# A change to a kernel

A Trainium2 kernel in raw Bass. Each change is traced through the code before it is run; then its result is given, and at the end why.

## The inputs

From the reference program:

~~~python
D_MODEL = 1024
BATCH = 1
SEQ = 2048
DEPTH = 1
CHUNK = 64
HEAD_DIM = 64
N_HEADS_A = 8
KV_A = 2
GROUP_A = N_HEADS_A // KV_A
WINDOW = 128
WINDOW_CHUNKS = WINDOW // CHUNK
N_HEADS_B = 8
Q_BLOCK = 128
WIDTH_A = N_HEADS_A * HEAD_DIM
WIDTH_B = N_HEADS_B * HEAD_DIM
MIX_WIDTH = WIDTH_A + WIDTH_B
D_FF = ((8 * D_MODEL + 3 * 256 - 1) // (3 * 256)) * 256
SPLITS = (WIDTH_A, KV_A * HEAD_DIM, KV_A * HEAD_DIM, WIDTH_B, WIDTH_B, WIDTH_B, N_HEADS_B)
IN_COLS = sum(SPLITS)
EPS = 1e-6
ATTN_SCALE = HEAD_DIM ** -0.5
NEG_INF = -1e30
kernel_name = 'hybrid_swa_sink_fox_adaln_block'
_drawn_inputs = setup_inputs
def setup_inputs(seed: int = 0) -> dict:
    key = jax.random.key(seed)
    ks = jax.random.split(key, 16)
    nrm = jax.random.normal
    D = D_MODEL
    return {
        'x': nrm(ks[0], (BATCH, SEQ, D), jnp.float32),
        'c': nrm(ks[1], (BATCH, D), jnp.float32),
        'w_ada': nrm(ks[2], (DEPTH, D, 6 * D), jnp.float32) * D ** -0.5,
        'b_ada': 0.02 * nrm(ks[3], (DEPTH, 6 * D), jnp.float32),
        'g_norm_mix': 1.0 + 0.02 * nrm(ks[4], (DEPTH, D), jnp.float32),
        'w_in': nrm(ks[5], (DEPTH, D, IN_COLS), jnp.float32) * D ** -0.5,
        'b_forget': jax.random.uniform(ks[6], (DEPTH, N_HEADS_B), jnp.float32, 1.0, 4.0),
        'sinks': 0.5 * nrm(ks[7], (DEPTH, N_HEADS_A), jnp.float32),
        'g_grp_a': 1.0 + 0.02 * nrm(ks[8], (DEPTH, WIDTH_A), jnp.float32),
        'g_grp_b': 1.0 + 0.02 * nrm(ks[9], (DEPTH, WIDTH_B), jnp.float32),
        'w_out': nrm(ks[10], (DEPTH, MIX_WIDTH, D), jnp.float32) * MIX_WIDTH ** -0.5,
        'g_norm_ffn': 1.0 + 0.02 * nrm(ks[11], (DEPTH, D), jnp.float32),
        'w_gate_up': nrm(ks[12], (DEPTH, D, 2 * D_FF), jnp.float32) * D ** -0.5,
        'w_down': nrm(ks[13], (DEPTH, D_FF, D), jnp.float32) * D_FF ** -0.5,
        'g_final': 1.0 + 0.02 * nrm(ks[14], (D,), jnp.float32),
    }
def setup_inputs(seed=0):
    import zlib
    import numpy as np
    out = dict(_drawn_inputs(seed))
    spreads = {}
    factors = {'g_norm_mix': 4.794,
     'sinks': 8.0,
     'g_grp_a': 7.115,
     'g_grp_b': 7.728,
     'g_norm_ffn': 4.846,
     'g_final': 2.917}
    for name, (base, spread) in spreads.items():
        noise = np.random.default_rng([zlib.crc32(name.encode()), seed]).standard_normal(out[name].shape)
        drawn = base * np.exp(spread * noise) if base else spread * noise
        out[name] = __import__('jax').numpy.asarray(drawn.astype(out[name].dtype))
    for name, factor in factors.items():
        out[name] = (out[name] * factor).astype(out[name].dtype)
    return out
~~~

## The kernel

This version passes the check below. Parts that the changes do not touch are left out, as marked.

~~~python
from contextlib import ExitStack
import concourse.bass as bass
from concourse import mybir
from concourse.alu_op_type import AluOpType as ALU
F32 = mybir.dt.float32
F32R = mybir.dt.float32r
ACT = mybir.ActivationFunctionType
AXX = mybir.AxisListType.X
P = 128
D = 1024
S = 2048
HD = 64
HA, KVA, HB = 8, 2, 8
GA = HA // KVA
WA, WB = HA * HD, HB * HD
DFF = 2816
EPS = 1e-6
START = 128
# ... lines 19 to 22 left out
RT = S // P
RG = 512
NRG = S // RG
TPG = RG // P
FT = DFF // P
QA0, KA0, VA0 = 0, WA, WA + KVA * HD
QB0 = VA0 + KVA * HD
KB0, VB0, FG0 = QB0 + WB, QB0 + 2 * WB, QB0 + 3 * WB
IN_COLS = FG0 + HB
PT = FG0 // P
# ... lines 33 to 35 left out
class Core:
    def __init__(self, nc, stack):
        self.nc, self.stack, self.stage_sems = nc, stack, []
# ... lines 39 to 44 left out
    def sbuf(self, name, shape, dt=F32, stack=None):
        return (stack or self.stack).enter_context(self.nc.sbuf_tensor(name, shape, dt))
    def banks(self, name, n, stack):
        return [stack.enter_context(self.nc.psum_tensor(f"{name}{i}", [P, RG], F32)) for i in range(n)]
    def sem(self, name):
        self.stage_sems.append(self.nc.alloc_semaphore(name=name))
# ... lines 51 to 66 left out
def f32(ap):
    return ap.bitcast(F32)
def stage_modulation(k, c, w_ada, vectors, ident_in, ones_in):
    nc = k.nc
    CH, SL = 12, 4
    with ExitStack() as st:
# ... lines 73 to 76 left out
        w = [k.sbuf(f"w_ada{s}", [P, DT, RG], stack=st) for s in range(SL)]
        row = k.sbuf("mod_row", [1, CH * RG], stack=st)
# ... lines 79 to 89 left out
        with nc.Block() as block:
            @block.sync
            def _(sp):
# ... lines 93 to 98 left out
                with sp.Fori(0, CH // SL) as i:
                    for s in range(SL):
                        sp.wait_ge(prod[s], START + i)
                        sp.dma_start(w[s][:, :, :], w_view[:, :, bass.ds((i * SL + s) * RG, RG)]).then_inc(w_in[s], 16)
# ... lines 103 to 107 left out
            def _(pe):
# ... lines 109 to 121 left out
                for j in range(48):
                    last = nc.tensor.matmul(small[1][:, j:j + 1], row[0:1, j * P:(j + 1) * P], k.ident[0:1, 0:1],
# ... lines 124 to 126 left out
            def _(dve):
# ... lines 128 to 131 left out
                with dve.Fori(0, CH // SL) as i:
                    for s in range(SL):
                        dve.wait_ge(prod[s], START + i + 1)
                        nc.vector.tensor_copy(row[0:1, bass.ds((i * SL + s) * RG, RG)], acc[s][0:1, :]).then_inc(row_ready[s], 1)
# ... lines 136 to 142 left out
def stage_input_norm(k, x, eps, h_hi, h_lo, stack):
    nc = k.nc
    NS = 2 * TPG
    with ExitStack() as st:
# ... lines 147 to 151 left out
        h = [k.sbuf(f"h_f32{s}", [P, RG], stack=st) for s in range(2)]
# ... lines 153 to 155 left out
        tr_done, h_ready, hi_ready, lo_ready = (k.sem("n_" + n) for n in ("t", "h", "hi", "lo"))
        x_rows = x.rearrange("o (t p) d -> (o t) p d", p=P)
        start_counts(k)
        with nc.Block() as block:
            @block.sync
            def _(sp):
                with sp.Fori(0, NRG // 2) as i:
                    for s in range(NS):
                        sp.wait_ge(tr_done, START + i * 2 * DT)
                        sp.dma_start(xs[s][:, :], x_rows[bass.ds(i * NS + s, 1), :, :].rearrange("o p d -> p (o d)"))\
                          .then_inc(x_in[s], 16)
            @block.scalar
            def _(act):
                with act.Fori(0, NRG // 2) as i:
                    for r in range(2):
# ... lines 171 to 177 left out
                        g = slice(r * TPG, (r + 1) * TPG)
# ... lines 179 to 200 left out
            def _(dve):
                with dve.Fori(0, NRG // 2) as i:
                    for r in range(2):
                        g = slice(r * TPG, (r + 1) * TPG)
# ... lines 205 to 210 left out
                        rows = bass.ds((i * 2 + r) * RG, RG)
                        for t in range(DT):
                            n = r * DT + t
                            dve.wait_ge(h_ready, START + i * 2 * DT + n + 1)
                            nc.vector.tensor_copy(h_hi[:, t, rows], h[n % 2][:, :]).then_inc(hi_ready, 1)
                            dve.wait_ge(hi_ready, START + i * 2 * DT + n + 1)
                            nc.vector.tensor_sub(h_lo[:, t, rows], h[n % 2][:, :], f32(h_hi[:, t, rows]))\
# ... lines 218 to 222 left out
def stage_projection(k, w_in, b_forget, h_hi, h_lo, proj, nf_dram):
    nc = k.nc
    with ExitStack() as st:
# ... lines 226 to 232 left out
        out = [k.sbuf(f"proj_out{s}", [P, S], stack=st) for s in range(2)]
        acc = [k.banks(f"proj_acc{s}_", NRG, st) for s in range(2)]
        logit, soft = out[0][0:HB, :], out[1][0:HB, :]
        one = k.sbuf("one_f", [HB, S], stack=st)
# ... lines 237 to 242 left out
        with nc.Block() as block:
            @block.sync
            def _(sp):
# ... lines 246 to 248 left out
                with sp.Fori(0, PT // 2) as i:
                    for s in range(2):
                        sp.wait_ge(w_lo[s], START + i)
                        sp.dma_start(raw[s][:, :, :], w_view[:, :, bass.ds((i * 2 + s) * P, P)]).then_inc(w_ld[s], 16)
            @block.tensor
            def _(pe):
                pe.wait_ge(f_split, START + 2)
                for r in range(NRG):
                    for t in range(DT):
                        a = slice(r * RG, (r + 1) * RG)
# ... lines 259 to 261 left out
                with pe.Fori(0, PT // 2) as i:
                    for s in range(2):
# ... lines 264 to 267 left out
                        for r in range(NRG):
                            a = slice(r * RG, (r + 1) * RG)
# ... lines 270 to 274 left out
            def _(act):
                act.wait_ge(f_in, START + 32)
                for r in range(NRG):
                    act.wait_ge(f_acc, START + r + 1)
                    nc.scalar.activation(logit[:, r * RG:(r + 1) * RG], acc[1][r][0:HB, :], ACT.Identity,
# ... lines 280 to 289 left out
                with act.Fori(0, PT // 2) as i:
                    for s in range(2):
                        act.wait_ge(saved[s], START + i * 16)
                        for r in range(NRG):
                            act.wait_ge(done[s], START + i * NRG + r + 1)
                            nc.scalar.activation(out[s][:, r * RG:(r + 1) * RG], acc[s][r][:, :], ACT.Copy)\
                              .then_inc(copied[s], 1)
                        act.wait_ge(copied[s], START + (i + 1) * NRG)
                        act.dma_start(proj[bass.ds((i * 2 + s) * P, P), :], out[s][:, :]).then_inc(saved[s], 16)
# ... lines 299 to 321 left out
                with dve.Fori(1, PT // 2) as i:
                    for s in range(2):
                        split(i, s)
def stage_attention_b(k, proj, nf_dram, mask_in, y):
    nc = k.nc
    NP = HB // 2
    units = [(hh, g) for hh in range(2) for g in (3, 2, 1, 0)]
    NU, UH = len(units), len(units) // 2
# ... lines 330 to 340 stand in the diff
        k_lo = [k.sbuf(f"bk_lo{s}", [P, S], F32R, stack=st) for s in range(2)]
        v_st = [k.sbuf(f"bv{s}", [P, RT, P], F32R, stack=st) for s in range(2)]
        nf = [k.sbuf(f"b_nf{s}", [P, S], stack=st) for s in range(2)]
        pf = [k.sbuf(f"b_pf{s}", [P, RT], stack=st) for s in range(2)]
        bias = [k.sbuf(f"b_bias{s}", [P, S], stack=st) for s in range(2)]
        mask = k.sbuf("b_mask", [P, P], stack=st)
        prob = [[k.sbuf(f"b_p{s}_{t}", [P, S], stack=st) for t in range(TPG)] for s in range(2)]
        mx = k.sbuf("b_mx", [P, TPG], stack=st)
        m8 = k.sbuf("b_m8", [P, 2], stack=st)
# ... lines 350 to 357 stand in the diff
        y_out = k.sbuf("b_y_out", [P, RT, 2 * HD], stack=st)
        sc = k.banks("b_sc", SB, st)
        tp = k.banks("b_tp", TB, st)
        oacc = k.banks("b_oacc", 1, st)[0]
        yt = k.banks("b_yt", 1, st)[0]
        vt = k.banks("b_vt", 1, st)[0]
        names = ("mask_in", "sc_done", "sc_used", "bias_row", "bias_ready", "mx", "neg_m", "exp", "tp_done",
                 "hi_ready", "lo_ready", "o_done", "ot_ready", "yt_done", "half", "ysum", "y_ready", "rden")
        (mask_ld, sc_done, sc_used, bias_row, bias_ready, mx_ready, neg_ready, exp_done, tp_done, hi_ready, lo_ready,
# ... lines 367 to 370 left out
        names = ("qk_in", "v_in", "qk_hi", "qk_ready", "pf", "vt_done", "v_hi", "v_lo")
        qk_ld, v_ld, qk_hi, qk_ready, pf_ready, vt_done, v_hi, v_lo = (k.sem("b_" + n) for n in names)
        def tiles_to(u):
            return K0[u + 1] if u >= 0 else K0[u + 1 + NU] - NK
        def turn(i, prepare, step, end):
            for u in range(NU):
                for m in range(n_tiles[u]):
                    step(i, u, m)
                    if u % UH == 1 and 1 <= m < 1 + PIECES:
                        hh = 1 - u // UH
                        prepare(i * 2 + (1 if hh else 2), hh, m - 1, i * NK + (0 if hh else K0[UH]),
                                i * NT + (0 if hh else UH * TPG), i + (1 if hh else 2))
            end(i)
        def share(u, m):
            if not u:
                return range(0)
            lag = 1 if n_tiles[u] == TPG else 2
            n, of = n_tiles[u - 1], n_tiles[u] - lag
            return range(max(0, m - lag) * n // of, max(0, m + 1 - lag) * n // of)
        start_counts(k)
        with nc.Block() as block:
# ... lines 392 to 402 stand in the diff
                    sp.dma_start(nf[hh][:, :], nf_dram[bass.ds(h, 1), :].to_broadcast([P, S])).then_inc(nf_ld[hh], 16)
                sp.dma_start(mask[:, :], mask_in).then_inc(mask_ld, 16)
                load(0, 0, 0, 0)
                with sp.Fori(0, NP) as i:
                    load(i * 2 + 1, i * 2 + 1, 1, i * NT)
                    load((i * 2 + 2) % HB, i * 2 + 2, 0, i * NT + UH * TPG)
            @block.gpsimd
            def _(pool):
                pool.wait_ge(mask_ld, START + 16)
                with pool.Fori(0, NP) as i:
                    for u, (hh, g) in enumerate(units):
                        if u % UH == 0:
                            pool.wait_ge(nf_ld[hh], START + (i + 1) * 16)
                            pool.wait_ge(pf_ready, START + i * 2 + hh + 1)
                        for t in range(TPG):
                            n, q = u * TPG + t, g * TPG + t
                            ub, tb = (n - 2) // TPG, (n - 2) % TPG
                            c = tiles_to(ub - 1) + (tb + 1) * (units[ub][1] + 1)
                            wait_apart(pool, passed[0], sc_used, START + i * NK + c)
                            b = bias[n % 2]
                            nc.gpsimd.tensor_scalar(b[:, 0:(q + 1) * P], nf[hh][:, 0:(q + 1) * P], 1.0, pf[hh][:, q:q + 1],
                                                    ALU.mult, ALU.add).then_inc(bias_row, 1)
                            pool.wait_ge(bias_row, START + i * NT + n + 1)
                            nc.gpsimd.tensor_tensor(b[:, q * P:(q + 1) * P], b[:, q * P:(q + 1) * P], mask[:, :], ALU.add)\
                              .then_inc(bias_ready, 1)
# ... lines 428 to 434 stand in the diff
                    wait_apart(pe, passed[2], v_lo, START + m * 2 + b)
                    for j in range(8):
                        last = nc.tensor.transpose(vt[:, j * HD:(j + 1) * HD], v_in[:, (b * 8 + j) * P:(b * 8 + j + 1) * P],
                                                   k.ident[0:HD, 0:HD])
                    last.then_inc(vt_done, 1)
                def scores(i, u, m):
                    hh, g = units[u]
                    t, c = m // (g + 1), m % (g + 1)
                    q, n = g * TPG + t, K0[u] + m
                    if u % UH == 0 and m == 0:
                        pe.wait_ge(qk_ready, START + i * 4 + hh * 2 + 2)
                    w = RG if c < g else (t + 1) * P
                    pe.wait_ge(sc_used, START + i * NK + (n - SB + 1 if n >= SB else 0))
                    a, b = slice(q * P, (q + 1) * P), slice(c * RG, c * RG + w)
                    nc.tensor.matmul(sc[n % SB][:, 0:w], q_st[hh][:, a], k_hi[hh][:, b], start=True, stop=False)
                    nc.tensor.matmul(sc[n % SB][:, 0:w], q_st[hh][:, a], k_lo[hh][:, b], start=False, stop=True)\
                      .then_inc(sc_done, 1)
                def transposes(i, u, j):
                    g, n = units[u][1], K0[u] + j
                    if j == 0:
                        pe.wait_ge(exp_done, START + i * NT + (u + 1) * TPG)
                    pe.wait_ge(lo_ready, START + i * NK + n - TB + 1)
                    for t in range(max(0, j - g * TPG), TPG):
                        last = nc.tensor.transpose(tp[n % TB][:, t * P:(t + 1) * P],
                                                   prob[u % 2][t][:, j * P:(j + 1) * P], k.ident[:, :])
                    last.then_inc(tp_done, 1)
                def products(i, u, j):
                    hh, g = units[u]
                    n = K0[u] + j
                    c0 = max(0, j - g * TPG) * P
                    if j == 0:
                        pe.wait_ge(ot_ready, START + i * NU + u)
# ... lines 467 to 474 stand in the diff
                    pe.wait_ge(sum_ready, START + i * NU + u)
# ... lines 476 to 496 stand in the diff
                with pe.Fori(0, NP) as i:
                    turn(i, prepare, step, end)
# ... lines 499 to 505 stand in the diff
                    act.wait_ge(o_done, START + tiles)
                    nc.scalar.activation(v_st[hh][:, b * 8:(b + 1) * 8, 0:HD],
                                         vt[:, :].rearrange("p (j d) -> p j d", d=HD), ACT.Copy).then_inc(v_hi, 1)
                def exps(i, n):
                    u, t = n // TPG, n % TPG
                    w = (units[u][1] * TPG + t + 1) * P
                    if t == 0:
                        act.wait_ge(rden_ready, START + i * NU + u - 1)
                    act.wait_ge(neg_ready, START + i * NT + n + 1)
                    nc.scalar.activation(prob[u % 2][t][:, 0:w], prob[u % 2][t][:, 0:w], ACT.Exp,
                                         bias=neg_m[:, n % 2:n % 2 + 1], scale=SCALE,
                                         accum_out=den[:, u % 2, t:t + 1]).then_inc(exp_done, 1)
                def part(i, u, js):
                    g = units[u][1]
                    for j in js:
                        n = K0[u] + j
# ... lines 522 to 528 stand in the diff
                    nc.scalar.activation(ot[:, :], oacc[:, :], ACT.Copy).then_inc(ot_ready, 1)
                def finish(i, u):
                    act.wait_ge(yt_done, START + i * NU + u + 1)
                    act.wait_ge(sum_ready, START + i * NU + u)
                    nc.scalar.activation(y_half[:, :, :], yt[:, :].rearrange("p (t c) -> p t c", c=P)[:, :, HD:P],
# ... lines 534 to 551 stand in the diff
                    act.dma_start(y[:, bass.ds(WA + i * P, P)].rearrange("(t p) c -> p t c", p=P), y_out[:, :, :])\
                       .then_inc(y_saved, 16)
                for piece in range(PIECES):
                    prepare(0, 0, piece, 0, 0, 1)
                with act.Fori(0, NP) as i:
                    turn(i, prepare, step, end)
                act.wait_ge(y_saved, START + NP * 16)
# ... lines 559 to 577 stand in the diff
                                                -1.0, None, ALU.mult).then_inc(pf_ready, 1)
                    if b >= 0:
                        dve.wait_ge(v_hi, START + m * 2 + b + 1)
                        v = v_st[hh][:, b * 8:(b + 1) * 8, :]
                        nc.vector.tensor_sub(v[:, :, HD:P], vt[:, :].rearrange("p (j d) -> p j d", d=HD),
                                             f32(v[:, :, 0:HD])).then_inc(v_lo, 1)
                def logits(i, u, m):
                    g = units[u][1]
                    t, c = m // (g + 1), m % (g + 1)
                    n, x = u * TPG + t, K0[u] + m
                    if c == 0:
                        dve.wait_ge(bias_ready, START + i * NT + n + 1)
                    if m == 0:
                        dve.wait_ge(tp_done, START + i * NK + tiles_to(u - 2))
                    w = RG if c < g else (t + 1) * P
                    cols = slice(c * RG, c * RG + w)
                    wait_apart(dve, passed[1], sc_done, START + i * NK + x + 1)
                    nc.vector.tensor_tensor_reduce(out=prob[u % 2][t][:, cols], in0=sc[x % SB][:, 0:w],
                                                   in1=bias[n % 2][:, cols], scale=1.0, scalar=INV_SCALE * NEG,
                                                   op0=ALU.add, op1=ALU.max, accum_out=mx[:, c:c + 1]).then_inc(sc_used, 1)
                    if c == g:
                        dve.wait_ge(sc_used, START + i * NK + x + 1)
                        nc.vector.reduce_max(m8[:, n % 2:n % 2 + 1], mx[:, 0:g + 1], AXX).then_inc(mx_ready, 1)
                        dve.wait_ge(mx_ready, START + i * NT + n + 1)
                        dve.wait_ge(exp_done, START + i * NT + n - 1)
                        nc.vector.tensor_scalar(neg_m[:, n % 2:n % 2 + 1], m8[:, n % 2:n % 2 + 1], -SCALE, None,
                                                ALU.mult).then_inc(neg_ready, 1)
                def part(i, u, js):
                    g = units[u][1]
                    for j in js:
# ... lines 608 to 614 stand in the diff
                    dve.wait_ge(y_ready, START + i * NU + u)
                    nc.vector.reciprocal(rden[:, :], den[:, u % 2, :]).then_inc(rden_ready, 1)
                def finish(i, u):
                    hh, g = units[u]
                    dve.wait_ge(half_ready, START + i * NU + u + 1)
                    nc.vector.tensor_add(y_sum[:, :, :], yt[:, :].rearrange("p (t c) -> p t c", c=P)[:, :, 0:HD],
                                         y_half[:, :, :]).then_inc(sum_ready, 1)
                    dve.wait_ge(sum_ready, START + i * NU + u + 1)
                    dve.wait_ge(rden_ready, START + i * NU + u + 1)
                    if u == 0:
                        dve.wait_ge(y_saved, START + i * 16)
# ... lines 626 to 643 stand in the diff
                with dve.Fori(0, NP) as i:
                    turn(i, prepare, step, end)
def stage_attention_a(k, proj, band_in, sinks, y):
    nc = k.nc
    with ExitStack() as st:
        q_in = k.sbuf("aq_in", [P, GA, S], stack=st)
        q_st = k.sbuf("aq", [P, GA, S], F32R, stack=st)
        k_in = k.sbuf("ak_in", [P, S], stack=st)
        k_hi = k.sbuf("ak_hi", [P, S], F32R, stack=st)
        k_lo = k.sbuf("ak_lo", [P, S], F32R, stack=st)
        v_in = k.sbuf("av_in", [HD, S], stack=st)
        v_st = k.sbuf("av", [P, RT, P], F32R, stack=st)
# ... lines 656 to 666 left out
        pt_hi = [k.sbuf(f"a_pt_hi{s}", [P, RG], F32R, stack=st) for s in range(2)]
        pt_lo = [k.sbuf(f"a_pt_lo{s}", [P, RG], F32R, stack=st) for s in range(2)]
        ot = k.sbuf("a_ot", [P, RG], stack=st)
# ... lines 670 to 673 left out
        tp = k.banks("a_tp", 2, st)
        oacc = k.banks("a_oacc", 1, st)[0]
        yt = k.banks("a_yt", 1, st)[0]
        vt = k.banks("a_vt", 2, st)
        qk_ld, v_ld, band_ld, qk_hi, qk_ready = (k.sem("a_" + n) for n in ("qk_in", "v_in", "band_in", "qk_hi", "qk_ready"))
        vt_done, v_hi, v_lo, zeroed = (k.sem("a_" + n) for n in ("vt_done", "v_hi", "v_lo", "zeroed"))
        names = ("sc_done", "logits", "mx", "m", "neg_m", "exp", "sink_e", "den", "rden", "tp_done",
                 "hi_ready", "lo_ready", "o_done", "ot_ready", "yt_done", "half", "ysum", "y_ready")
        (sc_done, logits, mx_ready, m_ready, neg_ready, exp_done, sink_done, den_ready, rden_ready, tp_done,
         hi_ready, lo_ready, o_done, ot_ready, yt_done, half_ready, sum_ready, y_ready) = (k.sem("a_" + n) for n in names)
# ... lines 684 to 689 left out
        with nc.Block() as block:
            @block.sync
            def _(sp):
                with sp.Fori(0, KVA) as i:
                    sp.wait_ge(qk_ready, START + i * 2)
                    for half in range(2):
                        rows = slice(half * HD, (half + 1) * HD)
                        sp.dma_start(k_in[rows, :], proj[bass.ds(KA0 + i * HD, HD), :]).then_inc(qk_ld, 16)
                        sp.dma_start(q_in[rows, :, :], proj[bass.ds(QA0 + i * GA * HD, GA * HD), :]
                                     .rearrange("(g d) s -> d g s", d=HD)).then_inc(qk_ld, 16)
                    sp.wait_ge(vt_done, START + i * 2)
                    sp.dma_start(v_in[:, :], proj[bass.ds(VA0 + i * HD, HD), :]).then_inc(v_ld, 16)
                    sp.wait_ge(logits, START + i * RT)
                    sp.wait_ge(sink_done, START + i * RT)
                    sp.dma_start(band[:, :, :], band_in[bass.ds(i, 1), :, :, :].rearrange("o p g c -> p (o g) c"))\
                      .then_inc(band_ld, 16)
                    sp.dma_start(sink[:, :], sinks[:, bass.ds(i * GA, GA)].to_broadcast([P, GA])).then_inc(band_ld, 16)
            @block.tensor
            def _(pe):
                with pe.Fori(0, KVA) as i:
# ... lines 710 to 716 left out
                    pe.wait_ge(qk_ready, START + i * 2 + 2)
                    def scores(j):
                        pe.wait_ge(logits, START + i * RT + j)
                        c0 = HD if j else P
                        keys = slice((j - 1) * P + c0, (j + 1) * P)
                        for g in range(GA):
                            q = q_st[:, g, j * P:(j + 1) * P]
                            nc.tensor.matmul(sc[0][:, g, c0:], q, k_hi[:, keys], start=True, stop=False)
                            last = nc.tensor.matmul(sc[0][:, g, c0:], q, k_lo[:, keys], start=False, stop=True)
                        last.then_inc(sc_done, 1)
                    def products(j):
                        pe.wait_ge(exp_done, START + i * RT + j + 1)
                        pe.wait_ge(zeroed, START + 2)
                        mine = [(n, a) for n, (x, a) in enumerate(tiles) if x == j]
                        for n, a in mine:
                            pe.wait_ge(lo_ready, START + i * NK + (n - 1 if n >= 2 else 0))
                            for g in range(GA):
                                last = nc.tensor.transpose(tp[n % 2][:, g * P:(g + 1) * P],
                                                           prob[j % 2][:, g, a * P:(a + 1) * P], k.ident[:, :])
                            last.then_inc(tp_done, 1)
                        for n, a in mine:
                            if n == mine[0][0]:
                                pe.wait_ge(ot_ready, START + i * RT + j)
                            pe.wait_ge(lo_ready, START + i * NK + n + 1)
                            v = v_st[:, j - 1 + a, :]
                            nc.tensor.matmul(oacc[:, :], v, pt_hi[n % 2][:, :], start=(n == mine[0][0]), stop=False)
                            nc.tensor.matmul(oacc[:, :], v, pt_lo[n % 2][:, :], start=False, stop=(n == mine[-1][0]))\
                              .then_inc(o_done, 1)
                        pe.wait_ge(ot_ready, START + i * RT + j + 1)
                        pe.wait_ge(sum_ready, START + i * RT + j)
                        for g in range(GA):
                            last = nc.tensor.transpose(yt[:, g * P:(g + 1) * P], ot[:, g * P:(g + 1) * P], k.ident[:, :])
                        last.then_inc(yt_done, 1)
                    pe.wait_ge(v_lo, START + i * 2 + 2)
                    scores(0)
                    for j in range(RT):
                        if j + 1 < RT:
                            scores(j + 1)
                        products(j)
            @block.scalar
            def _(act):
                with act.Fori(0, KVA) as i:
                    for b in range(2):
                        act.wait_ge(vt_done, START + i * 2 + b + 1)
                        act.wait_ge(o_done, START + i * NK)
                        nc.scalar.activation(v_st[:, b * 8:(b + 1) * 8, 0:HD],
                                             vt[b][:, :].rearrange("p (j d) -> p j d", d=HD), ACT.Copy).then_inc(v_hi, 1)
                    def exps(j):
                        act.wait_ge(neg_ready, START + i * RT + j + 1)
                        c0 = HD if j else P
                        for g in range(GA):
                            p = prob[j % 2][:, g, c0:]
                            last = nc.scalar.activation(p, p, ACT.Exp, bias=neg_m[:, j % 2, g:g + 1],
                                                        accum_out=den[:, j % 2, g:g + 1])
                        last.then_inc(exp_done, 1)
                        nc.scalar.activation(sink_e[:, j % 2, :], sink_m[:, j % 2, :], ACT.Exp).then_inc(sink_done, 1)
                    def copies(j):
                        mine = [n for n, (x, _) in enumerate(tiles) if x == j]
                        for n in mine:
                            act.wait_ge(tp_done, START + i * NK + n + 1)
                            act.wait_ge(o_done, START + i * NK + (n - 1 if n >= 2 else 0))
                            nc.scalar.activation(pt_hi[n % 2][:, :], tp[n % 2][:, :], ACT.Copy).then_inc(hi_ready, 1)
                        act.wait_ge(o_done, START + i * NK + mine[-1] + 1)
                        act.wait_ge(yt_done, START + i * RT + j)
                        nc.scalar.activation(ot[:, :], oacc[:, :], ACT.Copy).then_inc(ot_ready, 1)
                        act.wait_ge(yt_done, START + i * RT + j + 1)
                        act.wait_ge(sum_ready, START + i * RT + j)
                        nc.scalar.activation(y_half[:, :, :], yt[:, :].rearrange("p (t c) -> p t c", c=P)[:, :, HD:P],
                                             ACT.Copy).then_inc(half_ready, 1)
                        act.wait_ge(y_ready, START + i * RT + j + 1)
                        act.dma_start(y[j * P:(j + 1) * P, bass.ds(i * GA * HD, GA * HD)],
                                      y_out[j % 2][:, :, :].rearrange("p g d -> p (g d)")).then_inc(y_saved[j % 2], 16)
                    exps(0)
                    for j in range(RT):
                        if j + 1 < RT:
                            exps(j + 1)
# ... lines 793 to 796 left out
            def _(dve):
                for s in range(2):
                    nc.vector.memset(prob[s][:, :, 0:HD], 0.0).then_inc(zeroed, 1)
                with dve.Fori(0, KVA) as i:
                    dve.wait_ge(qk_ld, START + (i + 1) * 64)
                    dve.wait_ge(sc_done, START + i * RT)
                    nc.vector.tensor_copy(k_hi[:, :], k_in[:, :]).then_inc(qk_hi, 1)
                    nc.vector.tensor_copy(q_st[:, :, :], q_in[:, :, :]).then_inc(qk_hi, 1)
                    dve.wait_ge(qk_hi, START + i * 2 + 2)
                    nc.vector.tensor_sub(k_lo[:, :], k_in[:, :], f32(k_hi[:, :])).then_inc(qk_ready, 1)
                    nc.vector.tensor_sub(q_st[HD:P, :, :], q_in[HD:P, :, :], f32(q_st[HD:P, :, :])).then_inc(qk_ready, 1)
                    for b in range(2):
                        dve.wait_ge(v_hi, START + i * 2 + b + 1)
                        v = v_st[:, b * 8:(b + 1) * 8, :]
                        nc.vector.tensor_sub(v[:, :, HD:P], vt[b][:, :].rearrange("p (j d) -> p j d", d=HD),
                                             f32(v[:, :, 0:HD])).then_inc(v_lo, 1)
                    def maxima(j):
                        s = j % 2
                        c0 = HD if j else P
# ... lines 816 to 820 left out
                        nc.vector.scalar_tensor_tensor(prob[s][:, :, c0:], sc[0][:, :, c0:], SCALE, band[:, :, c0 - HD:],
                                                       ALU.mult, ALU.add).then_inc(logits, 1)
                        dve.wait_ge(logits, START + n)
                        nc.vector.reduce_max(mx[:, s, :], prob[s][:, :, c0:], AXX).then_inc(mx_ready, 1)
# ... lines 825 to 830 left out
                    def outputs(j):
# ... lines 832 to 838 left out
                        for x in [x for x, (u, _) in enumerate(tiles) if u == j]:
                            dve.wait_ge(hi_ready, START + i * NK + x + 1)
                            nc.vector.tensor_sub(pt_lo[x % 2][:, :], tp[x % 2][:, :], f32(pt_hi[x % 2][:, :])).then_inc(lo_ready, 1)
# ... lines 842 to 855 left out
def stage_output(k, y, x, w_out, w_gate_up, w_down, eps, out):
# ... lines 857 to 859 left out
    with ExitStack() as st:
# ... lines 861 to 864 left out
        act_hi = k.sbuf("act_hi", [P, FT, RG], F32R, stack=st)
        act_lo = k.sbuf("act_lo", [P, FT, RG], F32R, stack=st)
        h_hi = k.sbuf("g_hi", [P, DT, RG], F32R, stack=st)
        h_lo = k.sbuf("g_lo", [P, DT, RG], F32R, stack=st)
        xt = k.sbuf("xt", [P, DT, RG], stack=st)
        assert nc.sbuf_base >= act_at + 2 * FT * RG * 4 and act_at % 32 == 0
        rows = nc.alloc_sbuf_tensor_at("rows", [P, 2 * TPG + 1, D], F32, offset=act_at)
        y_row = [rows[:, t, :] for t in range(TPG)]
        x_row = [rows[:, TPG + t, :] for t in range(TPG)]
        o_row = y_row
        junk = rows[:, 2 * TPG, :]
        tmp = [k.sbuf(f"o_tmp{s}", [P, RG], stack=st) for s in range(2)]
        sq_hi = k.sbuf("sq_hi", [P, RG], F32R, stack=st)
        sq_lo = k.sbuf("sq_lo", [P, RG], F32R, stack=st)
        rms = k.sbuf("o_rms", [P, RG], stack=st)
        rstd = k.sbuf("o_rstd", [P, RG], stack=st)
# ... lines 881 to 900 left out
        one = lambda v, n: v[bass.ds(n, 1), :, :].rearrange("o p d -> p (o d)")
        start_counts(k)
        with nc.Block() as block:
            @block.sync
            def _(sp):
# ... lines 906 to 909 left out
                with sp.Fori(0, NRG) as r:
                    with sp.Fori(0, N_OUT // NSLOT) as a:
                        for s in range(NSLOT):
                            load((s, r * PER + a), raw[s][:, :, :], wo_v[:, :, bass.ds((a * NSLOT + s) * P, P)])
                    with sp.Fori(0, FT // 2) as a:
                        for s in range(NSLOT):
                            col = (a * 2 + s // 2) * P + (s % 2) * DFF
                            load((s, r * PER + a + N_OUT // NSLOT), raw[s][:, :, :], wg_v[:, :, bass.ds(col, P)])
                    with sp.Fori(0, DT // 4) as a:
                        for n in range(12):
                            t0, nt = DOWN[n % 3]
                            load((n % NSLOT, r * PER + (N_OUT + N_UP) // NSLOT + a * 3 + n // NSLOT),
                                 raw[n % NSLOT][:, 0:nt, :], wd_v[:, t0:t0 + nt, bass.ds((a * 4 + n // 3) * P, P)])
            @block.tensor
            def _(pe):
# ... lines 925 to 931 left out
                def sums(r, half):
                    for t in range(DT):
                        n = half * DT + t
# ... lines 935 to 938 left out
                with pe.Fori(0, NRG) as r:
# ... lines 940 to 974 left out
                    for n in range(2 * TPG):
                        q, half = n // 2, n % 2
                        pe.wait_ge(S_["o_ready"], START + r * (2 * TPG) + (n - 3 if n >= 4 else 0))
                        for t in range(4):
                            last = nc.tensor.transpose(bank[n % 4][:, t * P:(t + 1) * P],
                                                       xt[:, half * 4 + t, q * P:(q + 1) * P], k.ident[:, :])
                        last.then_inc(S_["fin_t"], 1)
            @block.scalar
            def _(act):
                def squares(r, half):
                    for t in range(DT):
                        n = half * DT + t
                        act.wait_ge(S_["final" if half else "resid"], START + r * DT + t + 1)
                        act.wait_ge(S_["sq_lo"], START + r * (2 * DT) + (n - 1 if n >= 2 else 0))
                        nc.scalar.activation(tmp[t % 2][:, :], xt[:, t, :], ACT.Square).then_inc(S_["sq"], 1)
                    act.wait_ge(S_["sum"], START + r * (2 * DT) + (half + 1) * DT)
                    nc.scalar.activation(rms[:, :], bank[7][:, :], ACT.Sqrt, bias=eps[:, 0:1], scale=1.0 / D)\
                      .then_inc(S_["rms"], 1)
                with act.Fori(0, NRG) as r:
# ... lines 994 to 1008 left out
                    for n in range(2 * DT):
                        t = n % DT
                        act.wait_ge(S_["tr"], START + r * (2 * DT) + n + 1)
                        if n < DT:
                            act.wait_ge(S_["h_lo"], START + r * (2 * DT) + (n - 1 if n >= 2 else 0))
                            nc.scalar.activation(tmp[n % 2][:, :], bank[n % 4][:, :], ACT.Copy,
                                                 scale=k.cols[:, V_GGRP + t:V_GGRP + t + 1]).then_inc(S_["tr_copied"], 1)
                        else:
                            nc.scalar.activation(xt[:, t, :], bank[n % 4][:, :], ACT.Copy).then_inc(S_["tr_copied"], 1)
# ... lines 1018 to 1029 left out
                    for n in range(2 * TPG):
                        q, half = n // 2, n % 2
                        act.wait_ge(S_["fin_t"], START + r * (2 * TPG) + n + 1)
                        nc.scalar.activation(o_row[q][:, half * RG:(half + 1) * RG], bank[n % 4][:, :], ACT.Copy)\
                          .then_inc(S_["o_ready"], 1)
                        if half:
# ... lines 1036 to 1039 left out
            def _(dve):
# ... lines 1041 to 1047 left out
                def square_parts(r, half):
                    for t in range(DT):
                        n = half * DT + t
# ... lines 1051 to 1055 left out
                    dve.wait_ge(S_["rms"], START + r * 2 + half + 1)
                    nc.vector.reciprocal(rstd[:, :], rms[:, :]).then_inc(S_["rstd"], 1)
                    dve.wait_ge(S_["rstd"], START + r * 2 + half + 1)
# ... lines 1059 to 1062 left out
                with dve.Fori(0, NRG) as r:
# ... lines 1064 to 1066 left out
                    for t in range(TPG):
                        for a in range(2):
                            c = slice(a * WA, (a + 1) * WA)
# ... lines 1070 to 1091 left out
                    def gated(a, n):
# ... lines 1093 to 1098 left out
                        nc.vector.tensor_copy(act_hi[:, bass.ds(ft, 1), :].rearrange("p o n -> p (o n)"), tmp[n][:, :])\
                          .then_inc(S_["act_hi"], 1)
                        dve.wait_ge(S_["act_hi"], START + f + 1)
                        nc.vector.tensor_sub(act_lo[:, bass.ds(ft, 1), :].rearrange("p o n -> p (o n)"), tmp[n][:, :],
                                             f32(act_hi[:, bass.ds(ft, 1), :].rearrange("p o n -> p (o n)")))\
# ... lines 1104 to 1113 left out
                    def finish(a, t):
                        dve.wait_ge(w_used[(3 * t + 2) % NSLOT], START + r * PER + DN0 + a * 3 + (3 * t + 2) // NSLOT + 1)
                        col = bass.ds(a * 4 + t, 1)
                        nc.vector.scalar_tensor_tensor(xt[:, col, :].rearrange("p o n -> p (o n)"), bank[4 + t % 2][:, :],
                                                       k.mod[:, bass.ds(a * 4 + t + 5 * DT, 1)],
# ... lines 1119 to 1131 left out
def build(nc, x, c, w_ada, b_ada, g_norm_mix, w_in, b_forget, sinks, g_grp_a, g_grp_b, w_out, g_norm_ffn,
          w_gate_up, w_down, g_final, ident, ones, mask, band, out):
    proj = nc.dram_tensor("proj_t", (PT * P, S), F32, kind="Internal").ap()
    nf = nc.dram_tensor("neg_f8", (HB, S), F32, kind="Internal").ap()
    y = nc.dram_tensor("y_heads", (S, WA + WB), F32, kind="Internal").ap()
# ... lines 1137 to 1140 left out
    with ExitStack() as stack:
# ... lines 1142 to 1151 left out
        with ExitStack() as st:
            h_hi = k.sbuf("h_hi", [P, DT, S], F32R, stack=st)
            h_lo = k.sbuf("h_lo", [P, DT, S], F32R, stack=st)
            stage_input_norm(k, x, eps, h_hi, h_lo, st)
            k.end_stage()
            stage_projection(k, w_in, b_forget, h_hi, h_lo, proj, nf)
            k.end_stage()
        stage_attention_b(k, proj, nf, mask, y)
        k.end_stage()
        stage_attention_a(k, proj, band, sinks, y)
# ... lines 1162 to 1177 left out
def kernel(**inputs):
# ... lines 1179 to 1183 left out
    for name, a in [(n, np.ascontiguousarray(inputs[n])) for n in _INS] + list(_constants().items()):
        arrays[f"in_{name}"] = a
        args.append(nc.dram_tensor(f"in_{name}", a.shape, mybir.dt.from_np(a.dtype), kind="ExternalInput").ap())
    args.append(nc.dram_tensor("out", (1, S, D), F32, kind="ExternalOutput").ap())
# ... lines 1188 to 1190 left out
~~~

## The check

Each version is built for the chip and then run in the instruction-level simulator with its race detector on. The run must end, and the outputs must be finite and agree with the reference within bounds. A version can fail by a data race, a semaphore race, a deadlock, NaN or inf, wrong values, a read of memory that it has not written, or a refusal by the build. The simulator fills memory that was never written with NaN and refuses most reads of bytes that still belong to an earlier tile. The race detector takes semaphore waits and drains, with what follows from them, as order. Queue order serves between TensorE's matmuls and transposes, except in the row-tile case below; on another engine it does not order a compute instruction's write after an earlier compute instruction's read, whatever the distance. It also counts as data races, when nothing orders them, two engines on one PSUM bank and 32-partition quadrant, reads included; two matmuls from different row tiles of one tiling mode into one bank and quadrant; and two Pool instructions in which different Q7 cores both read or both write the same 16 partitions, the cores being counted from each operand's start partition. A wait on an engine's compute instruction covers its earlier compute instructions. Most reads of SBUF or PSUM bytes last written under another tensor's name are refused, padding included.

## Change 1, to the kernel above

~~~diff
--- before.py
+++ after.py
@@ -330,11 +330,10 @@
     n_tiles = [TPG * (g + 1) for _, g in units]
     K0 = [sum(n_tiles[:u]) for u in range(NU + 1)]
     NK, NT = K0[-1], NU * TPG
-    SB, TB = 3, 2
+    SB, TB = 2, 3
     PIECES = 6
     with ExitStack() as st:
-        q_in = k.sbuf("bq_in", [P, S], stack=st)
-        k_in = k.sbuf("bk_in", [P, S], stack=st)
+        qk_in = k.sbuf("bqk_in", [P, S], stack=st)
         v_in = k.sbuf("bv_in", [HD, S], stack=st)
         q_st = [k.sbuf(f"bq{s}", [P, S], F32R, stack=st) for s in range(2)]
         k_hi = [k.sbuf(f"bk_hi{s}", [P, S], F32R, stack=st) for s in range(2)]
@@ -350,8 +349,8 @@
         neg_m = k.sbuf("b_neg_m", [P, 2], stack=st)
         den = k.sbuf("b_den", [P, 2, TPG], stack=st)
         rden = k.sbuf("b_rden", [P, TPG], stack=st)
-        pt_hi = [k.sbuf(f"b_pt_hi{s}", [P, RG], F32R, stack=st) for s in range(2)]
-        pt_lo = [k.sbuf(f"b_pt_lo{s}", [P, RG], F32R, stack=st) for s in range(2)]
+        pt_hi = [k.sbuf(f"b_pt_hi{s}", [P, RG], F32R, stack=st) for s in range(TB)]
+        pt_lo = [k.sbuf(f"b_pt_lo{s}", [P, RG], F32R, stack=st) for s in range(TB)]
         ot = k.sbuf("b_ot", [P, RG], stack=st)
         y_half = k.sbuf("b_y_half", [P, TPG, HD], stack=st)
         y_sum = k.sbuf("b_y_sum", [P, TPG, HD], stack=st)
@@ -392,11 +391,11 @@
             @block.sync
             def _(sp):
                 def load(h, m, hh, biases):
-                    sp.wait_ge(qk_ready, START + m * 2)
-                    for half in range(2):
-                        rows = slice(half * HD, (half + 1) * HD)
-                        sp.dma_start(q_in[rows, :], proj[bass.ds(QB0 + h * HD, HD), :]).then_inc(qk_ld, 16)
-                        sp.dma_start(k_in[rows, :], proj[bass.ds(KB0 + h * HD, HD), :]).then_inc(qk_ld, 16)
+                    for n, row in enumerate((KB0, QB0)):
+                        sp.wait_ge(qk_ready, START + m * 2 + n)
+                        for half in range(2):
+                            sp.dma_start(qk_in[half * HD:(half + 1) * HD, :], proj[bass.ds(row + h * HD, HD), :])\
+                              .then_inc(qk_ld, 16)
                     sp.wait_ge(vt_done, START + m * 2)
                     sp.dma_start(v_in[:, :], proj[bass.ds(VB0 + h * HD, HD), :]).then_inc(v_ld, 16)
                     sp.wait_ge(bias_ready, START + biases)
@@ -428,7 +427,7 @@
             @block.tensor
             def _(pe):
                 def prepare(m, hh, piece, tiles, biases, loads):
-                    b = piece - (PIECES - 2)
+                    b = piece - 2 if piece in (2, 3) else -1
                     if b < 0:
                         return
                     pe.wait_ge(v_ld, START + (m + 1) * 16)
@@ -467,8 +466,8 @@
                         if u % UH == 0:
                             pe.wait_ge(v_lo, START + i * 4 + hh * 2 + 2)
                     pe.wait_ge(lo_ready, START + i * NK + n + 1)
-                    nc.tensor.matmul(oacc[:, c0:RG], v_st[hh][:, j, :], pt_hi[n % 2][:, c0:RG], start=(j == 0), stop=False)
-                    nc.tensor.matmul(oacc[:, c0:RG], v_st[hh][:, j, :], pt_lo[n % 2][:, c0:RG],
+                    nc.tensor.matmul(oacc[:, c0:RG], v_st[hh][:, j, :], pt_hi[n % TB][:, c0:RG], start=(j == 0), stop=False)
+                    nc.tensor.matmul(oacc[:, c0:RG], v_st[hh][:, j, :], pt_lo[n % TB][:, c0:RG],
                                      start=False, stop=(j == n_tiles[u] - 1)).then_inc(o_done, 1)
                 def finish(i, u):
                     pe.wait_ge(ot_ready, START + i * NU + u + 1)
@@ -476,21 +475,25 @@
                     for t in range(TPG):
                         last = nc.tensor.transpose(yt[:, t * P:(t + 1) * P], ot[:, t * P:(t + 1) * P], k.ident[:, :])
                     last.then_inc(yt_done, 1)
+                waiting = []
                 def part(i, u, js):
                     for j in js:
                         transposes(i, u, j)
-                        if j:
-                            products(i, u, j - 1)
-                        if j == n_tiles[u] - 1:
-                            products(i, u, j)
+                        waiting.append((u, j))
+                        if len(waiting) > 2:
+                            products(i, *waiting.pop(0))
+                    if not js and waiting:
+                        products(i, *waiting.pop(0))
                 def step(i, u, m):
                     scores(i, u, m)
-                    if m == 0 and u >= 2:
+                    if m == 3 and u >= 2:
                         finish(i, u - 2)
                     part(i, u - 1, share(u, m))
                 def end(i):
+                    part(i, NU - 1, range(n_tiles[NU - 1]))
+                    while waiting:
+                        part(i, NU - 1, ())
                     finish(i, NU - 2)
-                    part(i, NU - 1, range(n_tiles[NU - 1]))
                     finish(i, NU - 1)
                 for piece in range(PIECES):
                     prepare(0, 0, piece, 0, 0, 1)
@@ -499,7 +502,7 @@
             @block.scalar
             def _(act):
                 def prepare(m, hh, piece, tiles, biases, loads):
-                    b = piece - (PIECES - 2)
+                    b = piece - 2 if piece in (2, 3) else -1
                     if b < 0:
                         return
                     act.wait_ge(vt_done, START + m * 2 + b + 1)
@@ -522,7 +525,7 @@
                         c0 = max(0, j - g * TPG) * P
                         act.wait_ge(tp_done, START + i * NK + n + 1)
                         act.wait_ge(o_done, START + i * NK + n - 1)
-                        nc.scalar.activation(pt_hi[n % 2][:, c0:RG], tp[n % TB][:, c0:RG], ACT.Copy).then_inc(hi_ready, 1)
+                        nc.scalar.activation(pt_hi[n % TB][:, c0:RG], tp[n % TB][:, c0:RG], ACT.Copy).then_inc(hi_ready, 1)
                 def copy_out(i, u):
                     act.wait_ge(o_done, START + i * NK + K0[u + 1])
                     act.wait_ge(yt_done, START + i * NU + u)
@@ -534,18 +537,19 @@
                                          ACT.Copy).then_inc(half_ready, 1)
                 def step(i, u, m):
                     t, c = m // (units[u][1] + 1), m % (units[u][1] + 1)
-                    if m == 0 and u >= 2:
-                        copy_out(i, u - 2)
                     if c == 0 and (u or t):
                         exps(i, u * TPG + t - 1)
+                    if m == 2 and u >= 2:
+                        copy_out(i, u - 2)
                     part(i, u - 1, share(u, m))
-                    if m == 0 and u >= 2:
+                    if m == 3 and u >= 2:
                         finish(i, u - 2)
                 def end(i):
+                    exps(i, NT - 1)
+                    part(i, NU - 1, range(2))
                     copy_out(i, NU - 2)
-                    exps(i, NT - 1)
+                    part(i, NU - 1, range(2, n_tiles[NU - 1]))
                     finish(i, NU - 2)
-                    part(i, NU - 1, range(n_tiles[NU - 1]))
                     copy_out(i, NU - 1)
                     finish(i, NU - 1)
                     act.wait_ge(y_ready, START + (i + 1) * NU)
@@ -559,19 +563,20 @@
             @block.vector
             def _(dve):
                 def prepare(m, hh, piece, tiles, biases, loads):
-                    b = piece - (PIECES - 2)
+                    b = piece - 2 if piece in (2, 3) else -1
                     if piece == 0:
-                        dve.wait_ge(qk_ld, START + (m + 1) * 64)
+                        dve.wait_ge(qk_ld, START + m * 64 + 32)
                         dve.wait_ge(sc_done, START + tiles)
-                        nc.vector.tensor_copy(k_hi[hh][:, :], k_in[:, :]).then_inc(qk_hi, 1)
+                        nc.vector.tensor_copy(k_hi[hh][:, :], qk_in[:, :]).then_inc(qk_hi, 1)
                     if piece == 1:
-                        nc.vector.tensor_copy(q_st[hh][:, :], q_in[:, :]).then_inc(qk_hi, 1)
-                    if piece == 2:
                         dve.wait_ge(qk_hi, START + m * 2 + 1)
-                        nc.vector.tensor_sub(k_lo[hh][:, :], k_in[:, :], f32(k_hi[hh][:, :])).then_inc(qk_ready, 1)
-                    if piece == 3:
+                        nc.vector.tensor_sub(k_lo[hh][:, :], qk_in[:, :], f32(k_hi[hh][:, :])).then_inc(qk_ready, 1)
+                    if piece == 4:
+                        dve.wait_ge(qk_ld, START + m * 64 + 64)
+                        nc.vector.tensor_copy(q_st[hh][:, :], qk_in[:, :]).then_inc(qk_hi, 1)
+                    if piece == 5:
                         dve.wait_ge(qk_hi, START + m * 2 + 2)
-                        nc.vector.tensor_sub(q_st[hh][HD:P, :], q_in[HD:P, :], f32(q_st[hh][HD:P, :])).then_inc(qk_ready, 1)
+                        nc.vector.tensor_sub(q_st[hh][HD:P, :], qk_in[HD:P, :], f32(q_st[hh][HD:P, :])).then_inc(qk_ready, 1)
                         dve.wait_ge(nf_ld[hh], START + loads * 16)
                         dve.wait_ge(bias_ready, START + biases)
                         nc.vector.tensor_scalar(pf[hh][:, :], nf[hh][:, :].rearrange("p (t c) -> p t c", c=P)[:, :, 0],
@@ -608,7 +613,7 @@
                         n = K0[u] + j
                         c0 = max(0, j - g * TPG) * P
                         dve.wait_ge(hi_ready, START + i * NK + n + 1)
-                        nc.vector.tensor_sub(pt_lo[n % 2][:, c0:RG], tp[n % TB][:, c0:RG], f32(pt_hi[n % 2][:, c0:RG]))\
+                        nc.vector.tensor_sub(pt_lo[n % TB][:, c0:RG], tp[n % TB][:, c0:RG], f32(pt_hi[n % TB][:, c0:RG]))\
                           .then_inc(lo_ready, 1)
                 def inverse(i, u):
                     dve.wait_ge(exp_done, START + i * NT + (u + 1) * TPG)
@@ -626,18 +631,23 @@
                     nc.vector.tensor_tensor(y_out[:, g * TPG:(g + 1) * TPG, hh * HD:(hh + 1) * HD], y_sum[:, :, :],
                                             rden[:, :].unsqueeze(2).to_broadcast([P, TPG, HD]), ALU.mult)\
                       .then_inc(y_ready, 1)
+                waiting = []
                 def step(i, u, m):
                     if m == 0 and u >= 2:
                         inverse(i, u - 2)
                     logits(i, u, m)
-                    part(i, u - 1, share(u, m))
-                    if m == 1 and u >= 2:
+                    while waiting:
+                        part(i, *waiting.pop(0))
+                    waiting.append((u - 1, share(u, m)))
+                    if m == 3 and u >= 2:
                         finish(i, u - 2)
                 def end(i):
                     inverse(i, NU - 2)
+                    while waiting:
+                        part(i, *waiting.pop(0))
+                    part(i, NU - 1, range(n_tiles[NU - 1]))
                     finish(i, NU - 2)
                     inverse(i, NU - 1)
-                    part(i, NU - 1, range(n_tiles[NU - 1]))
                     finish(i, NU - 1)
                 for piece in range(PIECES):
                     prepare(0, 0, piece, 0, 0, 1)
~~~

### Trace

1. The diff, hunk by hunk.
 - `SB, TB = 2, 3`; `q_in` and `k_in` merge into `qk_in`.
 - `pt_hi`/`pt_lo` get TB slots.
 - sync `load`: K rows then Q rows go into `qk_in`, with waits on `qk_ready` at m*2+n.
 - PE/ACT/DVE `prepare`: the V halves move to pieces 2 and 3; K work moves to pieces 0 and 1, Q work to 4 and 5.
 - PE `products` uses `n % TB`; PE `part` keeps a `waiting` list two deep; `finish` moves to m == 3; `end` is reordered.
 - ACT: slot index; `copy_out` moves to m == 2 and `finish` to m == 3; `end` is reordered.
 - DVE: slot index; `part` runs one step late through its own `waiting`; `finish` moves to m == 3; `end` is reordered.

2. Space. PSUM banks: sc 2 + tp 3 + oacc, yt and vt = 8 banks of 2 KiB, which is exactly what the Trainium skill (PSUM) gives per partition. SBUF: one 8 KiB buffer goes and two 2 KiB slots arrive, a net fall. No refusal here.

3. `qk_in` reuse. Can Q overwrite K before K is read? The Q DMA waits `qk_ready >= START + m*2 + 1`. That increment is the `k_lo` subtraction, which follows the `k_hi` copy through `qk_hi`. The next K load waits for (m+1)*2, which the Q subtraction gives. The count for K is m*64+32: only the two K DMAs can be in flight then, because the Q DMAs are held back. At 64 all four have landed. The buffer is written on both halves, partitions 0-63 and 64-127, before DVE reads it. This one is ordered.

4. V order. The v_in DMA sits behind the Q DMA on sync, so it needs the `k_lo` subtraction at piece 1. PE's V transposes come at piece 2, a step later, and `v_hi`/`v_lo` follow at pieces 2 and 3. In the prologue DVE does pieces 0 and 1 without needing PE, so there is no cycle.

5. Tile numbers. `n_tiles` = 16, 12, 8, 4, 16, 12, 8, 4 and K0 = 0, 16, 28, 36, 40, 56, 68, 76, 80, so NK = 80.
 Since 80 % 3 = 2, slot continuity breaks between turns. At n = 0 of the next turn slot 0 last held n = 78, while `lo_ready` asks only for the count through 77. Does anything else cover it? `end` on PE issues the products of 78 and 79, each after its `lo_ready`, so all earlier reads are done. For `pt_hi` within a turn, ACT waits `o_done` n-1, stricter than reuse at distance three needs; at the turn edge ACT's last `copy_out` waits `o_done` for all 80. That edge holds.

6. How far PE may run ahead. DVE now does `logits(i, u, m)` first, then the share appended in the previous step. So `lo_ready` for the share of step m comes only after `logits` of step m+1, which waits `sc_done` START + i*NK + x + 1 from PE's `scores` of step m+1. PE issues those scores after `part` of step m. The question: does PE's `part` ever wait, within one share, on a `lo_ready` of that same share? `products(j-2)` follows `transposes(j)`, so this happens when a share holds three tiles.

7. Share sizes.
 - u=1: n=16, of=12-2=10. m=2 gives range(0,1), m=3 range(1,3), the last, m=11, range(14,16). At most two.
 - u=2: n=12, of=6, two each; the last, m=7, is range(10,12).
 - u=3: lag is 1, n=8, of=3. m=0 is empty; m=1 gives range(0,2); m=2 gives range(8//3, 16//3) = range(2,5), three tiles; m=3 gives range(5,8).

8. First trips, u=1 and u=2, i=0. With two tiles j and j+1, PE emits products j-2 and j-1, both in an earlier share whose `pt_lo` DVE makes after the current logits, whose scores are already issued. At u=2, m=0 and m=1 the empty shares pop (0,14) and (0,15); DVE makes 15's `pt_lo` after `logits(2,0)`. ACT's `copy_out(0)` at m=2 waits `o_done` 16, now given. PE `finish(0)` at m=3 waits `ot_ready` 1, given. Those units run.

9. Step u=3, i=0, by hand on PE.
 - Entry: waiting = [(1,10), (1,11)].
 - m=0: `not js`, pops (1,10).
 - m=1: transposes 0 gives [(1,11), (2,0)]; transposes 1 makes three and pops (1,11), which needs `lo_ready` START+28. DVE supplies it after `logits(3,0)`. waiting = [(2,0), (2,1)].
 - m=2: `scores(3,2)` is issued. Transposes 2 pops (2,0), which needs `lo_ready` START+29 and `ot_ready` START+2. ACT's `copy_out(1)` comes at m=2 after `exps(0, 13)`, whose `neg_ready` comes from `logits(3,1)`. Transposes 3 pops (2,1), which needs START+30. DVE's step m=2 does `logits(3,2)` and then the m=1 share, tiles 28 and 29, so `lo_ready` reaches START+30.
 - Transposes 4 (n=32) waits `lo_ready` START + 32 - 3 + 1 = START+30, given. waiting = [(2,2), (2,3), (2,4)], so it pops (2,2): n=30, `pe.wait_ge(lo_ready, START + i * NK + n + 1)` = START+31.

10. Who raises START+31? Only DVE's subtraction for n=30, which belongs to the m=2 share, appended at the end of DVE's step m=2. It is popped in step m=3 after `logits(0, 3, 3)`, which waits `sc_done` START+40 (x = 39). The fortieth increment is `scores(0, 3, 3)` on PE, queued behind the blocked `products(2,2)`. PE waits on DVE and DVE on PE. The inside of `wait_apart` is left out, but its printed threshold is START + 40 and PE has issued 39 score tiles.

11. Could something break the cycle? `prepare` runs only at u%4 == 1. ACT holds neither needed increment: at m=2 its copy of n=32 waits `o_done` 31, which is behind the same products. The instruction order is fixed, so the cycle closes on every schedule in the first turn.

12. Weighing: the buffer sharing, bank count and slot edges close. The three-tile share at u=3, m=2 makes PE wait for a `pt_lo` that DVE defers past the next scores, certain and early. The forecast is a deadlock.

Verdict before the run: it deadlocks (chance of passing: 3 in 100).

### Result

The version deadlocked.

~~~text
DeadlockException: Deadlock detected!
simulate(): machine quiescent with 10 timeline(s) still parked — deadlock:
  Core 0: PE waits for DVE, DVE waits for PE.
  The program has branches, so an instruction said to be still to come may never run.
  Core 0: PE is stuck at I-2601 (Matmult, kernel.py:469): b_lo_ready (Sem110) is 158 and must be >= 159. DVE I-4144 (TensorTensor, kernel.py:616) adds 1 on each pass of its loop, and DVE is stuck in that loop at I-4426; 79 more instructions would add to it.
  Core 0: DVE is stuck at I-4426 (EventSemaphore, just before kernel.py:600): b_sc_done (Sem101) is 167 and must be >= 168. PE I-2097 (Matmult, kernel.py:449) adds 1 on each pass of its loop, and PE is stuck in that loop at I-2601; 79 more instructions would add to it.
  Core 0: ACT is stuck at I-3552 (Activation, kernel.py:528): b_o_done (Sem111) is 158 and must be >= 159. PE I-2223 (Matmult, kernel.py:470) adds 1 on each pass of its loop, and PE is stuck in that loop at I-2601; 79 more instructions would add to it.
  Core 0: PL is stuck at I-1923 (EventSemaphore, just before kernel.py:422): b_sc_used (Sem102) is 167 and must be >= 168. DVE I-9218 (ISA, kernel.py:600) adds 1 on each pass of its loop, and DVE is stuck in that loop at I-4426; 79 more instructions would add to 
~~~

## Trying a fix

Steps 9 and 10 found it: 158 and 159 on `b_lo_ready` are START+30 and START+31; 167 and 168 on `b_sc_done` are START+39 and START+40. The last line is cut. DVE must run three-tile shares undeferred, at u=3 and u=7, keeping PE's two-tile queue.

~~~diff
--- before.py
+++ after.py
@@ -640,4 +640,6 @@
                         part(i, *waiting.pop(0))
                     waiting.append((u - 1, share(u, m)))
+                    if len(share(u, m)) > 2:
+                        part(i, *waiting.pop(0))
                     if m == 3 and u >= 2:
                         finish(i, u - 2)
~~~

At u=3, m=2, DVE now subtracts tiles 30 to 32 before `logits(0, 3, 3)`, so `products(2,2)` gets START+31. ACT's copies need only `o_done` counts that PE gives inside the same share, and DVE's `finish` still follows. At u=7 the same holds, and `end` starts with an empty DVE list. Slots are unchanged. The risk is a race or a block that the first turn hid, perhaps through left-out `wait_apart`; a pass is likely. Chance of passing: 87 in 100.

The patched version passed the check.

The pass confirms that both engines get through u=3 and u=7 on every turn; it was not run on a chip. The patch cures the fault but gives up DVE's deferral at m=2 and m=3 of those two units. "DVE must run three-tile shares undeferred" is too strong: PE pops just the first tile of such a share before its next scores, so by the printed code subtracting that one in its own step would do (not run).

## Why change 1 failed

The rule is in the code: a counting wait is met only by an increment that is not itself queued behind that wait, whether directly or through another engine's wait. Before the change DVE ran `part(i, u - 1, share(u, m))` straight after its logits, so no subtraction of a step's share stood behind the wait for the next step's scores.

A chip would likely hang too (not run): the Trainium skill gives VectorE a strict FIFO, completes matmuls in program order, and lists unsatisfiable semaphore waits as a cause of hangs.

The trace in hindsight. The forecast of a deadlock was right. Steps 7, 9 and 10 decided it and hold: the three-tile share, the pop of (2,2), and the two counts that wait on each other.

Step 10 left the inside of `wait_apart` open; the message settles that DVE does stand on `b_sc_done`. Step 11's remark that ACT waits `o_done` 31 is also confirmed. The deadlocked run stops at u=3 of the first turn, past the loads and `prepare` pieces of the first two heads (steps 3 and 4) but before the slot edge at n=78 (step 5); the patched version keeps the lines of all three steps and passes.

To carry over. When one engine's share of work is deferred past a wait on another engine's next step, compare the largest share with the depth by which that other engine trails: here a share of three tiles against a trail of two closes a cycle, although shares of two run.
